# A change to a kernel

A Trainium2 kernel in raw Bass. Each change is traced through the code before it is run; then its result is given, and at the end why.

## The inputs

From the reference program:

~~~python
D_MODEL = 1024
BATCH = 1
SEQ = 256
DEPTH = 1
CHUNK = 64
MIX_WIDTH = D_MODEL
POOL_WIDTH = D_MODEL // 2
POOL_GROUPS = 4
POOL_GROUP_DIM = POOL_WIDTH // POOL_GROUPS
POOL_WINDOWS = (2, 4, 8, 16)
GDN_WIDTH = MIX_WIDTH - POOL_WIDTH
GDN_HEADS = 4
GDN_HEAD_DIM = GDN_WIDTH // GDN_HEADS
CONV_WIDTH = 4
D_FF = 4 * D_MODEL
EPS = 1e-6
IN_WIDTH = POOL_WIDTH + 4 * GDN_WIDTH + 2 * GDN_HEADS
DEPTH_2 = 2
N_MIXERS = 2
N_LAYERS_A = (DEPTH_2 + 1) // 2
N_LAYERS_B = DEPTH_2 // 2
SGU_BLOCK = 128
SGU_WIDTH = 2 * D_MODEL
SGU_GROUPS = 16
SGU_GROUP_DIM = SGU_WIDTH // SGU_GROUPS
RWKV_HEAD_DIM = 64
RWKV_HEADS = D_MODEL // RWKV_HEAD_DIM
DECAY_LORA = 64
AAA_LORA = 64
MV_LORA = 32
GATE_LORA = 128
FFN_HIDDEN = 4 * D_MODEL
RMS_EPS = 1e-6
LN_EPS = 1e-5
GN_EPS = 64e-5
_drawn_inputs = setup_inputs
def setup_inputs(seed=0):
    out = dict(first_inputs(seed))
    for name, value in second_inputs(seed + 1).items():
        if name != "x":
            out[name + "_2"] = value
    return out
def setup_inputs(seed=0):
    import zlib
    import numpy as np
    out = dict(_drawn_inputs(seed))
    spreads = {}
    factors = {'norm_mix': 2.822,
     'gdn_norm': 6.502,
     'norm_mlp': 3.088,
     'sgu_b_in_2': 4.931,
     'sgu_ln_g_2': 3.876,
     'sgu_ln_b_2': 8.0,
     'rwkv_w_lora_a_2': 8.0,
     'rwkv_w_lora_b_2': 8.0,
     'rwkv_a0_2': 5.141,
     'rwkv_ln_g_2': 5.074,
     'rwkv_ln_b_2': 8.0}
    for name, (base, spread) in spreads.items():
        noise = np.random.default_rng([zlib.crc32(name.encode()), seed]).standard_normal(out[name].shape)
        drawn = base * np.exp(spread * noise) if base else spread * noise
        out[name] = __import__('jax').numpy.asarray(drawn.astype(out[name].dtype))
    for name, factor in factors.items():
        out[name] = (out[name] * factor).astype(out[name].dtype)
    return out
~~~

## The kernel

This version passes the check below. Parts that the changes do not touch are left out, as marked.

~~~python
from contextlib import ExitStack
import concourse.bass as bass
import numpy as np
from concourse import mybir
F32 = mybir.dt.float32
F32R = mybir.dt.float32r
ALU = mybir.AluOpType
ACT = mybir.ActivationFunctionType
AX_X = mybir.AxisListType.X
P = 128
T = 256
D = 1024
KT = D // P
# ... lines 14 to 30 left out
U_SGU = U_FFN1 + 4 * FCH
U_SGO = U_SGU + 16
U_FFN2 = U_SGO + 8
U_LORA = U_FFN2 + 4 * FCH
U_RKV = U_LORA
# ... lines 36 to 50 left out
CMATS = {}
# ... lines 52 to 76 left out
        self.engine, self.semaphore, self.n = engine, semaphore, 0
    def add(self, instruction):
        instruction.then_inc(self.semaphore, 1)
        self.n += 1
        return self.n
    def settle(self, n=None):
        self.engine.wait_ge(self.semaphore, self.n if n is None else n)
# ... lines 84 to 86 left out
def build_on(ctx, nc, dram, out, last_phase):
# ... lines 88 to 92 left out
    on = {p: PHASES.index(p) <= PHASES.index(last_phase) for p in PHASES}
    n_units = {"mixer": U_FFN1, "ffn1": U_SGU, "sgu": U_FFN2, "ffn2": U_LORA, "rwkv": U_FFN3,
# ... lines 95 to 109 left out
    act_hi, act_lo = act_parts[:, 0], act_parts[:, 1]
# ... lines 111 to 119 left out
    banks = ctx.enter_context(nc.psum_tensor("banks", [P, 4096], F32))
    bank = [banks[:, 512 * b:512 * b + 512] for b in range(8)]
# ... lines 122 to 130 left out
    def vcol(name, k=0, n=1):
        a = VECS[name][0]
        return vec[:, a + k:a + k + n]
# ... lines 134 to 148 left out
    w_used = sem("unit_used")
# ... lines 150 to 162 left out
    a_hi = sem("activation_high")
# ... lines 164 to 166 left out
    sq_done = sem("squares")
    ss_done = sem("square_sums")
    r_done = sem("scales")
    x_done, x_tile = sem("residual"), sem("residual_last_but_one")
    X_MIX, X_FFN1, X_FIN, X_SGU, X_FFN2, X_RWKV, X_FFN3 = 0, 4, 8, 12, 16, 20, 24
# ... lines 172 to 188 left out
    half_copied, unit_taken, x_added = sem("half_copied"), sem("ffn_unit_taken"), sem("ffn_part_added")
    last_tile = sem("ffn_last_tile_in_psum")
    acc_ps = sem("accumulated")
    out_used = sem("output_activation_used")
    sq_folded = sem("squares_folded")
# ... lines 194 to 204 left out
    MX.sq = carve(10328, KT, T)
# ... lines 206 to 212 left out
    MX.Kd, MX.S = carve(14424, 4, P), carve(14936, 4, P)
# ... lines 214 to 235 left out
    FFN_U = [U_FFN1, U_FFN2, U_FFN3]
# ... lines 237 to 239 left out
    FB = Buffers()
    FB.r, FB.h = carve(0, 2, T), carve(512, 2, T)
    FB.sq = carve(2048, KT, T)
# ... lines 243 to 245 left out
    FB.slots = [slot_pair[:, 0], slot_pair[:, 1], slot_arena[:], slot_own[:]]
    FFN_ORDER = []
# ... lines 248 to 250 left out
    FFN_BANK = lambda m: 2 * (m % 3)
# ... lines 252 to 254 left out
    tiles_at = lambda b: banks[:, 512 * b:512 * b + 1024].rearrange("p (t n) -> p t n", t=2)[:, :, 0:T]
    FB_AT = [14336, 10248, 14336]
    FB.r2, FB.ss = [carve(o, T) for o in FB_AT], [carve(o + T, T) for o in FB_AT]
    FB.t = [[carve(o + 512 + 512 * i, 2, T) for i in range(2)] for o in FB_AT]
    SG = Buffers()
    SG.V = carve(0, CH, SGU_E)
    SG.U = carve(4096, GT, T)
    SG.sq = [carve(4096, KT, T), carve(6144, KT, T)]
    SG.ws = carve(8192, GT, P)
    SG.bv = carve(10240, SGU_E)
    SG.T = carve(12288, GT, P)
    SG.r = [carve(14336 + T * i, T) for i in range(2)]
    SG.ss = [carve(14848 + T * i, T) for i in range(2)]
    SG.g, SG.rc = sb("gating_norms", [P, KT]), sb("gating_scales", [P, CH])
    SG.y = [carve(14848 + 512 * i, 2, T) for i in range(2)]
    SG.stats = carve(15872, CH, 4, 6)
    SG.mv = carve(15920, CH, 2)
    SG.rs = carve(15924, CH, 1)
# ... lines 273 to 279 left out
    g_done, x_folded, rc_ps, u_raw = (sem(n) for n in (
        "gating_norms", "gating_squares_folded", "gating_scales_in_psum", "u_in"))
    FFN_A = [A_FFN1, A_FFN2, A_FFN3]
    FFN_X = [X_MIX, X_SGU, X_RWKV]
    FFN_XO = [X_FFN1, X_FFN2, X_FFN3]
    FFN_G = ["norm_mlp", "norm_ffn_g0", "norm_ffn_g1"]
    FFN_H = [0, 24, 40]
# ... lines 287 to 289 left out
    SQ = {"mixer": 0, "ffn1": 7, "sgu": 8, "ffn2": 10, "rwkv": 11, "ffn3": 15, "final": 16}
# ... lines 291 to 293 left out
    h_hi2, h_lo2 = (in_arena("mixer_input_" + n, o, [P, KT, T + 2], F32R) for n, o in (("high", 14368), ("low", 12296)))
    RW = Buffers()
    RW.H = carve(0, KT, T + 1)
    RW.V = carve(0, KT, T)
    RW.XS = carve(2056, KT, T)
    RW.XK = carve(10248, KT, T)
    RW.w0, RW.lb = over_hid[:, 0:D], over_hid[:, D:2 * D]
    RW.g_lb = carve(5128, D)
    RW.IP = carve(6152, KT, CH, P)
    RW.HW = carve(6152, T)
    RW.K = carve(8200, KT, T)
    RW.sq = over_act[:, 0:UNIT].rearrange("p (a b) -> p a b", b=T)
    RW.prev = [carve(4104 + T * i, T) for i in range(2)]
    RW.A = carve(10248, KT, T)
    RW.LD = carve(12296, CH, D)
    RW.R = carve(12296, KT, T)
    RW.PC = carve(14344, KT, CH, P + 1)
    RW.HG = carve(16408, T)
    RW.a = over_hid[:, :].rearrange("p (a b) -> p a b", b=T)
    RW.la_raw = arena[:, 12288:14336]
    RW.la_sc = [carve(4104 + 4096 * i, KT, 2 * P) for i in range(2)]
    RW.omm, RW.omka, RW.kk1k = carve(16664, 48), carve(16712, 8), carve(16720, 8)
    RW.pz, RW.stats, RW.mv, RW.rs = (carve(16728, 8), carve(16736, 8, 6), carve(16784, 8, 2), carve(16800, 8, 1))
    second = lambda s, h: raw[s][:, 1024 * h:1024 * h + 1024].rearrange("p (a b) -> p a b", b=P)
    small = lambda o, n: over_act[:, o:o + 8 * n].rearrange("p (a b) -> p a b", b=n)
    RW.W5, RW.X5, RW.L5 = small(0, 32), small(256, 32), small(512, 32)
    RW.W6, RW.X6, RW.L6 = small(1024, 64), small(1536, 64), small(2048, 64)
    later = lambda s, h: over_low[s][:, 1024 * h:1024 * h + 1024].rearrange("p (a b) -> p a b", b=P)
    RW.AK = [carve(14344, 8, P), later(0, 0), carve(14344, 8, P), second(3, 1)]
    RW.RK = [carve(7176, 8, P), later(1, 1), carve(7176, 8, P), second(3, 0)]
    RW.RB = [later(3, 0), later(0, 1), second(2, 0), carve(4104, 8, P)]
    RW.WTs = [small(2560, P), later(1, 0), small(2560, P), second(2, 1)]
    RW.YN = [small(3584, RN), small(3584, RN), carve(6152, 8, RN), carve(6664, 8, RN)]
    RW.RHS, RW.SA = carve(15368, 8, RN), carve(15880, 8, RN)
    RW.BON = over_act[:, 3584:4096].rearrange("p (a b) -> p a b", b=T)
    RW.tok, RW.Z = MX.qg, sb("state", [P, 2, P])
# ... lines 330 to 332 left out
    RW.DB, RW.LB, RW.WB = blocks(arena[:, 4104:5128]), blocks(arena[:, 6152:7176]), blocks(arena[:, 7176:8200])
    RW.WTB, RW.WWB = RW.DB, RW.LB
    RW.rB = RW.Z[:].rearrange("p a b -> p (a b)")
    RW.part = RW.Z[:].rearrange("p a b -> p (a b)")
    RW.KF = [RW.tok[:].rearrange("p a b -> p (a b)").rearrange("p (a b) -> p a b", b=T), carve(4104, 2, T),
             carve(4104 + 2 * T, 2, T)]
    RW.vtok = RW.XS.rearrange("p a b -> p (a b)").rearrange("p (m n) -> p m n", m=CH)
# ... lines 340 to 382 left out
    def _(sp):
# ... lines 384 to 397 left out
        def mlp(j, after_loop=lambda: None):
            up, down = ffn_v[j]
            u0 = FFN_U[j]
            if j == 2:
                sp.wait_ge(tail_ps, ps_at(3, "SA1"))
            inner(u0, up, 0)
            if j == 2:
                sp.wait_ge(tail_ps, ps_at(3, "Y"))
            inner(u0 + 1, up, 1)
            if j == 2:
                sp.wait_ge(tail_ps, ps_at(3, "Y"))
            for m in range(2, len(FFN_ORDER)):
                if m == 6 and j == 1 and on["rwkv"]:
                    load_lora_first()
                if m == len(FFN_ORDER) - 2:
                    after_loop()
                kind, *at = FFN_ORDER[m]
                if kind == "up":
                    inner(u0 + m, up, at[0])
                else:
                    q, n = at
                    inner(u0 + m, down[:, 8 * q:8 * q + 8, :], n)
        def load_sgu():
            sp.wait_ge(x_done, X_MIX + 4)
# ... lines 422 to 424 left out
        def load_lora_first():
            sp.wait_ge(x_done, X_SGU + 4)
# ... lines 427 to 478 left out
        for i, (a, b) in enumerate(OUT_TILES):
            sp.wait_ge(x_done, n_out + i + 1)
# ... lines 481 to 483 left out
    def _(pool):
        chain = Chain(pool, pool_chain)
# ... lines 486 to 497 left out
        for g in range(NPOOL):
            src = MX.pu[:, g, :]
            for d in range(g + 1):
# ... lines 501 to 504 left out
                    dst = MX.doubling[d % 2]
                    chain.add(pool.tensor_tensor(dst[:, lo:], src[:, lo:], src[:, lo - w:T + 16 - w], ALU.add))
                    src = dst
                else:
# ... lines 509 to 517 stand in the diff
                pool.wait_ge(a_hi, A_RWKV + 16 + k + 1)
                pool.wait_ge(a_lo, A_RWKV + 16 + k + 1)
                pool.tensor_scalar(RW.XS[:, k, :], RW.H[:, k, 1:T + 1], RW.omm[:, p:p + 1], None, ALU.mult)\
                    .then_inc(xs_part, 1)
            for k in range(KT):
                pool.wait_ge(xs_done, 16 + k + 1)
                pool.wait_ge(a_hi, A_RWKV + 24 + k + 1)
                pool.tensor_tensor(act_lo[:, k, :], RW.XS[:, k, :], f32(act_hi[:, k, :]), ALU.subtract)\
# ... lines 526 to 531 stand in the diff
        def high(u, i=None):
            s = u % RING
            if type(i) is int:
                u, i = u + 4 * i, None
            if i is None:
                act.wait_ge(landed[s], landed_value(u))
                if u >= RING:
                    act.wait_ge(w_used, u - RING + 1)
            else:
                act.wait_ge(landed[s], i * 16 + landed_value(u))
                act.wait_ge(w_used, i * 4 + (u - RING + 1))
            nc.scalar.activation(whi[s][:], raw[s][:], ACT.Copy).then_inc(hi_done, 1)
        def rsqrt_of_sums(dst, ps, n, eps=EPS):
            chain.add(nc.scalar.activation(dst, ps, ACT.Ln, scale=1.0 / n, bias=eps_col(eps)))
            chain.settle()
            return nc.scalar.activation(dst, dst, ACT.Exp, scale=-0.5)
# ... lines 548 to 553 left out
        for k in range(KT):
            act.wait_ge(x_in[k // 4], 16)
            nc.scalar.activation(act_hi[:, k, :], x[:, k, :], ACT.Copy, scale=vcol("norm_mix", k)).then_inc(a_hi, 1)
        def high_half(j, t):
            act.wait_ge(landed[j] if t else half_landed[j], 16)
            nc.scalar.activation(half_of(whi[j], t), half_of(raw[j], t), ACT.Copy).then_inc(hi_done if t else hi_half, 1)
        def x_squares(h):
            hs = slice(4 * h, 4 * h + 4)
            nc.scalar.activation(MX.sq[:, hs, :], x[:, hs, :], ACT.Square).then_inc(x_squared, 1)
# ... lines 563 to 570 left out
        nc.scalar.activation(wab_hi[:], MX.wab[:], ACT.Copy).then_inc(ab_col, 1)
# ... lines 572 to 581 left out
        def silu(i):
# ... lines 583 to 585 left out
            if i < 4:
                act.wait_ge(silu_done, i + 1)
                nc.scalar.activation(MX.sq[:, 2 * i:2 * i + 2, :], kq, ACT.Square).then_inc(sq_done, 1)
        def scale_of(i):
            act.wait_ge(ss_done, 2 + i)
            rsqrt_of_sums(MX.sq[:, 2 * i:2 * i + 2, :], two(bank[4 + i % 2][:]), 1.0).then_inc(r_done, 1)
        eight = lambda ap: ap.rearrange("p (a b) -> p a b", a=8)
        def take_x(n, dst, src):
            act.wait_ge(inv_x_ps, n)
            nc.scalar.activation(dst, eight(src), ACT.Copy).then_inc(inv_x, 1)
# ... lines 596 to 605 left out
        chain.add(nc.scalar.activation(s[5], s[1], ACT.Exp, scale=-1.0))
        chain.add(nc.scalar.activation(s[4][:, 0, :], vcol("a_log", 0, 4), ACT.Exp))
        chain.settle()
        chain.add(nc.scalar.activation(s[2], s[2], ACT.Exp, scale=-1.0))
# ... lines 610 to 649 left out
        for b in range(4):
            last = nc.scalar.activation(MX.WT[:, :, 32 * b:32 * b + 32],
                                        MX.E[:, :, 0:8].rearrange("p i n -> p n i"), ACT.Copy,
                                        scale=cm[:, CMATS["quads"][0] + b:CMATS["quads"][0] + b + 1])
        last.then_inc(mx_wide, 1)
        act.wait_ge(inv_d_ps, 2)
        nc.scalar.activation(MX.W6[32:64, :, 0:32], eight(bank[5][32:64, T:2 * T]), ACT.Copy).then_inc(inv_w, 1)
# ... lines 657 to 665 left out
        for m in range(CH):
            act.wait_ge(tr_ps, 2 + m)
            nc.scalar.activation(MX.Vt[:, 4 * m:4 * m + 4, :], bank[2 + m][:].rearrange("p (a b) -> p a b", a=4),
                                 ACT.Copy).then_inc(tr_done, 1)
# ... lines 670 to 674 left out
        nc.scalar.activation(MX.S[:], bank[7][:].rearrange("p (a b) -> p a b", a=4), ACT.Copy).then_inc(step_sb, 1)
        high(12)
        for g in range(NPOOL):
# ... lines 678 to 680 left out
            nc.scalar.activation(act_hi[:, g, :], two(bank[2 + g // 2][:])[:, g % 2, :], ACT.Copy,
                                 scale=vcol("pool_scale", g)).then_inc(a_hi, 1)
# ... lines 683 to 685 left out
        for h in range(2):
            act.wait_ge(step_ps, 5 + h)
            nc.scalar.activation(MX.R[:].rearrange("p (a c) b -> p a (c b)", a=4)[:, 2 * h:2 * h + 2, :],
                                 two(bank[h][:]), ACT.Square).then_inc(sq_done, 1)
        high(13)
        for h in range(2):
            act.wait_ge(ss_done, 6 + h)
            rsqrt_of_sums(MX.rko[:, 2 * h:2 * h + 2, :], two(bank[6 + h][:]), P).then_inc(r_done, 1)
        for h in range(NGDN):
            act.wait_ge(step_sb, 5 + h)
            nc.scalar.activation(act_hi[:, 4 + h, :], MX.mix[:, h, :], ACT.Copy).then_inc(a_hi, 1)
# ... lines 697 to 703 stand in the diff
                if j == 0:
                    act.wait_ge(*((out_used, k + 1) if k < KT - 1 else (w_used, u0)))
                elif j == 1:
                    if k == 0:
                        act.wait_ge(w_used, U_SGO)
                elif k in (0, 4):
                    act.wait_ge(wo_done, k // 4 + 1)
                elif k == 6:
                    act.wait_ge(w_used, u0)
                nc.scalar.activation(act_hi[:, k, :], x[:, k, :], ACT.Copy, scale=vcol(FFN_G[j], k)).then_inc(a_hi, 1)
            if j == 2:
                high(u0 + 1)
            high(u0 + 2)
            nc.scalar.activation(FB.sq[:], x[:], ACT.Square).then_inc(sq_done, 1)
            high(u0 + 3)
            def copy_half(m):
                act.wait_ge(w_used, u0 + m + 1)
                if FFN_ORDER[m][0] == "up":
                    act.wait_ge(h_sq, 16 * j + up_before(m))
                    dst = FB.r
                else:
                    d = down_before(m)
                    if d == 14:
                        act.wait_ge(x_done, FFN_XO[j] + 1)
                    elif d >= 2:
                        act.wait_ge(x_added, 12 * j + min(d - 1, 12))
                    dst = FB.t[j][d % 2]
                nc.scalar.activation(dst, halves_at(FFN_BANK(m))[:, :, 1, :], ACT.Copy).then_inc(half_copied, 1)
            def hidden_high(m):
                i = FFN_ORDER[m][1]
                act.wait_ge(h_sq, 16 * j + i + 1)
# ... lines 735 to 740 stand in the diff
                    hidden_high(m)
                if j == 1 and on["rwkv"] and m in (14, 18):
# ... lines 743 to 755 stand in the diff
                last = nc.scalar.activation(SG.sq[1][:, k, :], x[:, k, :], ACT.Square, scale=vcol("norm_final", k))
            last.then_inc(sq_done, 1)
            high(U_SGU + 3)
            act.wait_ge(ss_done, SS["sgu"] + 1)
# ... lines 760 to 762 left out
            for g in range(4):
                high(U_SGU + 4 + 2 * g)
# ... lines 765 to 768 left out
                high(U_SGU + 5 + 2 * g)
            def gated_high(q):
# ... lines 771 to 774 left out
                nc.scalar.activation(hid_hi[:, 2 * s:2 * s + 2, :], SG.y[s][:], ACT.Copy).then_inc(h_hi, 1)
            for c in range(8):
                act.wait_ge(u_raw, c + 1)
                for t in range(2):
                    nc.scalar.activation(SG.U[:, 2 * c + t, :], SG.U[:, 2 * c + t, :], ACT.Gelu,
                                         bias=vcol("b_in_u", 2 * c + t)).then_inc(u_act, 1)
                high(U_SGU + 12 + c)
# ... lines 782 to 787 left out
            log_exp()
            for q in range(1, 8):
                if q > 1:
                    gated_high(q)
# ... lines 792 to 806 stand in the diff
            def mix_part(q, k, xs):
                p = 8 * MIXES[3 + q] + k
                nc.scalar.activation(xs[:, k, :], RW.H[:, k, 1:T + 1], ACT.Copy, scale=RW.omm[:, p:p + 1])\
                    .then_inc(xs_part, 1)
            def mixed_high(q, k, xs):
# ... lines 812 to 814 left out
                elif q:
                    act.wait_ge(w_used, U_RKV + 4 * q)
                nc.scalar.activation(act_hi[:, k, :], xs[:, k, :], ACT.Copy).then_inc(a_hi, 1)
            def take_keys(c):
                act.wait_ge(w_used, U_RKV + c + 1)
                nc.scalar.activation(RW.K[:, 2 * c:2 * c + 2, :], two(bank[c % 2][:]), ACT.Copy).then_inc(k_taken, 1)
# ... lines 821 to 828 left out
            def key_scales(c):
                act.wait_ge(kn_ps, c + 1)
                ks = RW.a[:, 2 * c:2 * c + 2, :]
# ... lines 832 to 835 left out
                nc.scalar.activation(ks, ks, ACT.Exp, scale=-0.5).then_inc(kn_done, 1)
# ... lines 837 to 851 left out
            def take_values(c):
                act.wait_ge(w_used, U_RKV + 8 + c + 1)
                nc.scalar.activation(RW.V[:, 2 * c:2 * c + 2, :], two(bank[c % 2][:]), ACT.Copy).then_inc(v_taken, 1)
# ... lines 855 to 926 left out
            def take_x(q, l):
                act.wait_ge(inv_x_ps, XD + 2 * q + l + 1)
                act.wait_ge(inv_d_ps, XD + 2 * q + l - 1)
                if l == 0:
                    nc.scalar.activation(RW.X5[:], eight(bank[0][:, 0:T]), ACT.Copy).then_inc(inv_x, 1)
                else:
                    nc.scalar.activation(RW.X6[64:P, :, :], eight(bank[0][64:P, :]), ACT.Copy).then_inc(inv_x, 1)
            def take_w(q):
                act.wait_ge(inv_d_ps, XD + 2 * q + 1)
                nc.scalar.activation(RW.W6[32:64, :, 0:32], eight(bank[1][32:64, T:2 * T]), ACT.Copy).then_inc(inv_w, 1)
            def spread(dst, src, q, done):
                for b in range(4):
                    last = nc.scalar.activation(dst[:, :, 32 * b:32 * b + 32],
                                                src[:, :, 8 * q:8 * q + 8].rearrange("p i n -> p n i"), ACT.Copy,
                                                scale=cm[:, CMATS["quads"][0] + b:CMATS["quads"][0] + b + 1])
                last.then_inc(done, 1)
            def spread_w(q):
# ... lines 944 to 949 left out
                nc.scalar.activation(RW.W5[:], w, ACT.Copy).then_inc(wide_w, 1)
                for b in range(2):
                    rows = slice(32 * b, 32 * b + 32)
                    nc.scalar.activation(RW.W6[rows, :, rows], w[rows, :, :], ACT.Copy).then_inc(wide_w, 1)
# ... lines 954 to 960 left out
            def copied(p, name, dst, src):
                act.wait_ge(tail_ps, ps_at(p, name))
                nc.scalar.activation(dst, src, ACT.Copy).then_inc(tail_act, 1)
# ... lines 964 to 975 left out
            def output_high(ks):
                for k in ks:
                    act.wait_ge(out_done, k // 2 + 1)
                    nc.scalar.activation(act_hi[:, k, :], RW.R[:, k, :], ACT.Copy).then_inc(a_hi, 1)
# ... lines 980 to 985 left out
            nc.scalar.activation(RW.L6[0:64, :, :], left[0:64, :, 64:P], ACT.Copy).then_inc(l_masked, 1)
# ... lines 987 to 1018 left out
        if on["end"]:
            mlp(2)
            for c in range(3):
                act.wait_ge(x_done, X_FFN3 + c + 1)
                nc.scalar.activation(FB.sq[:, 2 * c:2 * c + 2, :], x[:, 2 * c:2 * c + 2, :], ACT.Square).then_inc(sq_done, 1)
            act.wait_ge(x_tile, 3)
            nc.scalar.activation(FB.sq[:, 6, :], x[:, 6, :], ACT.Square).then_inc(sq_done, 1)
            act.wait_ge(x_done, X_FFN3 + 4)
            nc.scalar.activation(FB.sq[:, 7, :], x[:, 7, :], ACT.Square).then_inc(sq_done, 1)
            act.wait_ge(ss_done, SS["final"] + 1)
            rsqrt_of_sums(FB.r2[2], bank[6][:, 0:T], D).then_inc(r_done, 1)
    @block.vector
    def _(dve):
        chain = Chain(dve, dve_chain)
        def low(u, i=None):
            s = u % RING
            dve.wait_ge(hi_done, u + 1 if i is None else i * 4 + (u + 1))
            nc.vector.tensor_tensor(wlo[s][:], raw[s][:], f32(whi[s][:]), ALU.subtract).then_inc(lo_done, 1)
# ... lines 1037 to 1044 left out
        nc.vector.tensor_tensor(SG.g[:], vcol("norm_final", 0, 8), vcol("norm_mix_g0", 0, 8), ALU.mult).then_inc(g_done, 1)
        for k in range(KT):
            dve.wait_ge(x_in[k // 4], 16)
            dve.wait_ge(a_hi, A_MIX + k + 1)
# ... lines 1049 to 1059 left out
        nc.vector.tensor_tensor(MX.sq[:, 0:2, :], MX.sq[:, 0:2, :], MX.sq[:, 2:4, :], ALU.add).then_inc(sq_done, 1)
# ... lines 1061 to 1252 left out
        for g in range(NPOOL):
            dve.wait_ge(a_hi, A_OUT + 2 * (g // 2) + 2)
            nc.vector.scalar_tensor_tensor(act_lo[:, g, :], two(bank[2 + g // 2][:])[:, g % 2, :], vcol("pool_scale", g),
                                           f32(act_hi[:, g, :]), ALU.mult, ALU.subtract).then_inc(a_lo, 1)
# ... lines 1257 to 1259 left out
        dve.wait_ge(sq_done, 7)
# ... lines 1261 to 1267 left out
        for h in range(NGDN):
            dve.wait_ge(a_hi, A_OUT + 4 + h + 1)
            nc.vector.tensor_tensor(act_lo[:, 4 + h, :], MX.mix[:, h, :], f32(act_hi[:, 4 + h, :]), ALU.subtract)\
                .then_inc(a_lo, 1)
        def mlp_low(j, c):
            for k in (2 * c, 2 * c + 1):
                dve.wait_ge(x_done, FFN_X[j] + c + 1)
                dve.wait_ge(a_hi, FFN_A[j] + k + 1)
                nc.vector.scalar_tensor_tensor(act_lo[:, k, :], x[:, k, :], vcol(FFN_G[j], k), f32(act_hi[:, k, :]),
                                               ALU.mult, ALU.subtract).then_inc(a_lo, 1)
        def residual(c, bk, done, count):
            dve.wait_ge(done, count + c + 1)
            xs = x[:, 2 * c:2 * c + 2, :]
            nc.vector.tensor_tensor(xs, xs, two(bank[bk][:]), ALU.add).then_inc(x_done, 1)
# ... lines 1282 to 1290 left out
        def halved(sq, dst):
            for n in (4, 2):
                chain.add(nc.vector.tensor_tensor(sq[:, 0:n, :], sq[:, 0:n, :], sq[:, n:2 * n, :], ALU.add))
                chain.settle()
            return nc.vector.tensor_tensor(dst, sq[:, 0, :], sq[:, 1, :], ALU.add)
        def gating_low(c):
            for k in (2 * c, 2 * c + 1):
                dve.wait_ge(x_done, X_FFN1 + c + 1)
                dve.wait_ge(a_hi, A_SGU + k + 1)
                nc.vector.scalar_tensor_tensor(act_lo[:, k, :], x[:, k, :], SG.g[:, k:k + 1], f32(act_hi[:, k, :]),
                                               ALU.mult, ALU.subtract).then_inc(a_lo, 1)
        def mixer_low(c):
            if c == 0:
                nc.vector.memset(f32(h_hi2[:, :, 0:1]), 0.0)
                nc.vector.memset(f32(h_lo2[:, :, 0:1]), 0.0).then_inc(h_edge, 1)
            for k in (2 * c, 2 * c + 1):
                dve.wait_ge(x_done, X_FFN2 + c + 1)
                dve.wait_ge(a_hi, A_RWKV + k + 1)
                nc.vector.scalar_tensor_tensor(h_lo2[:, k, 1:T + 1], x[:, k, :], vcol("norm_mix_g1", k),
                                               f32(h_hi2[:, k, 1:T + 1]), ALU.mult, ALU.subtract).then_inc(a_lo, 1)
        def mlp(j, after_sum=lambda c: None):
# ... lines 1312 to 1319 stand in the diff
                chain.settle()
                chain.add(nc.vector.reciprocal(FB.r2[j], FB.r2[j]))
            def add_half(m, t):
                dve.wait_ge(half_copied, 31 * j + m + 1)
                nc.vector.tensor_tensor(t, t, halves_at(FFN_BANK(m))[:, :, 0, :], ALU.add).then_inc(unit_taken, 1)
                dve.wait_ge(unit_taken, 31 * j + m + 1)
            def up_taken(m):
                add_half(m, FB.r)
                nc.vector.scalar_tensor_tensor(FB.h, FB.r, 0.0, FB.r, ALU.max, ALU.mult).then_inc(h_sq, 1)
            def hidden_low(m):
                i = FFN_ORDER[m][1]
                slot = FB.slots[i % 4]
                dve.wait_ge(h_hi, h0 + i + 1)
                nc.vector.tensor_tensor(slot[:, 1], FB.h, f32(slot[:, 0]), ALU.subtract).then_inc(h_lo, 1)
            def down_taken(m):
                q, n = FFN_ORDER[m][1:]
                t = FB.t[j][down_before(m) % 2]
                add_half(m, t)
                chain.add(nc.vector.tensor_tensor(t, t, over(FB.r2[j], 2), ALU.mult))
                if q:
                    dve.wait_ge(x_added, 12 * j + 4 * (q - 1) + n + 1)
                chain.settle()
                xs = x[:, 2 * n:2 * n + 2, :]
                nc.vector.tensor_tensor(xs, xs, t, ALU.add).then_inc(x_done if q == 3 else x_added, 1)
            for m in range(len(FFN_ORDER) - 1):
                if FFN_ORDER[m][0] == "up":
# ... lines 1346 to 1355 stand in the diff
                if j == 1 and on["rwkv"]:
                    if m in (8, 12):
                        scale_lora((m - 8) // 4)
                    elif m in (16, 20):
                        n = (m - 16) // 4
# ... lines 1361 to 1381 stand in the diff
                chain.add(nc.vector.tensor_scalar(RW.omka, vcol("k_a", 0, 8), -1.0, 1.0, ALU.mult, ALU.add))
                chain.add(nc.vector.tensor_scalar(RW.kk1k, vcol("k_k", 0, 8), 1024.0, None, ALU.mult))
                chain.settle()
                dve.wait_ge(la_in, 48)
            v = RW.la_raw.rearrange("p (k n) -> p k n", k=KT)
            for m, a, b in ((3, 0, 64), (4, 64, P), (5, P, 2 * P)):
                mu = (RW.omm[:, 8 * m:8 * m + 8], vcol("mu", 8 * m, 8))[n].rearrange("p (k n) -> p k n", n=1)
# ... lines 1389 to 1396 left out
        if on["ffn1"]:
            mlp(0, lambda c: gating_low(c) if on["sgu"] else None)
        if on["sgu"]:
            r1, r2 = SG.r
            def fold(v):
                dve.wait_ge(sq_done, SQ["sgu"] + v + 1)
                halved(SG.sq[v], SG.ss[v]).then_inc(x_folded, 1)
# ... lines 1404 to 1407 left out
            dve.wait_ge(r_done, RD["sgu"] + 1)
            dve.wait_ge(ss_done, SS["sgu"] + 2)
            chain.add(nc.vector.tensor_tensor(r2, r1, r1, ALU.mult))
            chain.settle()
            nc.vector.tensor_tensor(r2, r2, bank[7][:, 0:T], ALU.mult).then_inc(norm_done, 1)
            dve.wait_ge(r_done, RD["sgu"] + 2)
            nc.vector.tensor_tensor(r2, r2, r1, ALU.mult).then_inc(norm_done, 1)
# ... lines 1415 to 1421 left out
            def final_norm(k):
                ins = nc.vector.scalar_tensor_tensor(x[:, k, :], x[:, k, :], vcol("norm_final", k), r1, ALU.mult,
                                                     ALU.mult)
                if k % 2:
                    ins.then_inc(x_done, 1)
# ... lines 1427 to 1502 left out
            for c in range(4):
                accumulated(ACC_SGU, c, U_FFN2)
                xs = x[:, 2 * c:2 * c + 2, :]
                nc.vector.tensor_tensor(xs, xs, two(bank[2 + c][:]), ALU.add).then_inc(x_done, 1)
# ... lines 1507 to 1512 left out
        if on["rwkv"]:
            dve.wait_ge(r_done, RD["rwkv"] + 1)
# ... lines 1515 to 1521 left out
            def mixed_low(q, k, xs):
                dve.wait_ge(a_hi, A_RWKV + 8 * (q + 1) + k + 1)
# ... lines 1524 to 1526 left out
            def take_receptance(c):
                dve.wait_ge(w_used, U_RKV + 4 + c + 1)
# ... lines 1529 to 1578 left out
                nc.vector.scalar_tensor_tensor(RW.H[:, k, 1:T + 1], x[:, k, :], vcol("norm_mix_g1", k), RW.rB,
                                               ALU.mult, ALU.mult).then_inc(h_ready, 1)
# ... lines 1581 to 1708 left out
            def output_low(ks):
                for k in ks:
                    dve.wait_ge(a_hi, A_WO + k + 1)
# ... lines 1712 to 1783 left out
        if on["end"]:
# ... lines 1785 to 1790 left out
            for a, b in OUT_TILES:
                xs = x[:, a:b, :]
                nc.vector.tensor_tensor(xs, xs, over(FB.r2[2], b - a), ALU.mult).then_inc(x_done, 1)
    @block.tensor
    def _(pe):
# ... lines 1796 to 1835 left out
        def project_low_last(u, b, a0):
            s = u % RING
            h, l = (w[s][:, :].rearrange("p (k n) -> p k n", k=KT) for w in (whi, wlo))
            parts = [(k, slice(t * P, t * P + P), bank[b][:, t * T:t * T + T], t) for t in range(2) for k in range(KT)]
            pe.wait_ge(lo_done, u + 1)
            for k, cs, dst, t in parts:
                pe.wait_ge(a_hi, a0 + k + 1)
# ... lines 1843 to 1881 left out
        def input_squares():
            pe.wait_ge(const_set, 1)
            pe.wait_ge(sq_done, 1)
            sum_squares(MX.sq, 2, bank[7][:, 0:T]).then_inc(ss_done, 1)
# ... lines 1886 to 1904 left out
        def norms(i):
            pe.wait_ge(sq_done, 2 + i)
# ... lines 1907 to 2074 left out
        def mixed_out(c, ks, done=None):
# ... lines 2076 to 2089 left out
        for c in range(4):
            mixed_out(c, range(4))
            if c < 2:
                pe.wait_ge(sq_done, 6 + c)
# ... lines 2094 to 2113 left out
        def mlp(j):
            u0, h0, a0 = FFN_U[j], FFN_H[j], FFN_A[j]
            def wide(dst, l_hi, l_lo, parts, start, stop):
                nc.tensor.matmul(two(dst), l_hi, parts, start=start, stop=False, skip_group_check=True)
                return nc.tensor.matmul(dst[:, T:2 * T], l_lo, parts[:, 0, :], start=False, stop=stop,
                                        skip_group_check=True)
            def begin(m):
                q = (u0 + m) % RING
                pe.wait_ge(lo_done, u0 + m + 1)
                if m >= 3:
                    pe.wait_ge(unit_taken, 31 * j + m - 2)
                return (w[q][:, :].rearrange("p (k n) -> p k n", k=KT) for w in (whi, wlo))
            def up(m):
                h, l = begin(m)
                for t in range(2):
                    for k in range(KT):
                        if m == 0 and t == 0:
                            pe.wait_ge(a_lo, a0 + k + 1)
                        cs = slice(t * P, t * P + P)
                        ins = wide(bank[FFN_BANK(m) + t], h[:, k, cs], l[:, k, cs], act_parts[:, :, k, :],
                                   start=k == 0, stop=k == KT - 1)
# ... lines 2135 to 2151 stand in the diff
                    for k in range(KT):
                        cs, parts = slice(t * P, t * P + P), hidden_of(3, k)
                        ins = split_matmul(bank[FFN_BANK(m) + t][:, 0:T], h[:, k, cs], l[:, k, cs], parts[:, 0, :],
                                           parts[:, 1, :], start=k == 0, stop=k == KT - 1)
                    ins.then_inc(w_used if t else last_tile, 1)
            for m0 in range(0, len(FFN_ORDER), 8):
                for m in range(m0, m0 + 4):
                    up(m)
# ... lines 2160 to 2172 stand in the diff
            mlp(0)
        if on["sgu"]:
            def row_sums(q):
                if q >= 2:
                    pe.wait_ge(t_done, q - 1)
# ... lines 2178 to 2181 left out
            def square_sum(v):
                pe.wait_ge(x_folded, v + 1)
                nc.tensor.matmul(bank[6 + v][:, 0:T], ones, SG.ss[v], start=True, stop=True).then_inc(ss_done, 1)
# ... lines 2185 to 2190 left out
            for c in range(8):
# ... lines 2192 to 2194 left out
                pe.wait_ge(lo_done, u + 1)
                if g >= 2 and half == 0:
                    pe.wait_ge(v_raw, 2 * (g - 1))
                for m in range(CH):
                    ms = slice(m * P, m * P + P)
# ... lines 2200 to 2205 stand in the diff
                    if c == 2 and m == 0:
                        square_sum(1)
                    if c == 3 and m == 0:
                        scales_by_token()
# ... lines 2210 to 2243 left out
        if on["ffn2"]:
            mlp(1)
        if on["rwkv"]:
            def input_sums(c):
                pe.wait_ge(sq_done, SQ["rwkv"] + c + 1)
                for k in (2 * c, 2 * c + 1):
                    ins = nc.tensor.matmul(bank[6][:, 0:T], ones, RW.sq[:, k, :], start=k == 0, stop=k == KT - 1)
                return ins
            def small_products(k):
                pe.wait_ge(a_lo, A_RWKV + k + 1)
                for b in range(2):
                    ns = slice(b * P, b * P + P)
                    split_matmul(bank[4 + b][:, 0:T], la_hi[0][:, k, ns], la_lo[0][:, k, ns], h_hi2[:, k, 1:T + 1],
                                 h_lo2[:, k, 1:T + 1], start=k == 0, stop=k == KT - 1, skip_group_check=True)
                    ins = split_matmul(bank[4 + b][:, T:2 * T], la_hi[1][:, k, ns], la_lo[1][:, k, ns], h_hi2[:, k, 0:T],
                                       h_lo2[:, k, 0:T], start=False, stop=k == KT - 1, skip_group_check=True)
# ... lines 2260 to 2270 stand in the diff
            ins.then_inc(lora_ps, 1)
            def unit(n):
                if n >= 2:
                    pe.wait_ge((k_taken, r_taken, v_taken)[(n - 2) // 4], (n - 2) % 4 + 1)
                a0 = A_RWKV + 8 * (1 + n // 4)
                if n == 8:
                    project_low_last(U_RKV + n, n % 2, a0)
                    return
                if n % 4 < 3 or n == 11:
                    project(U_RKV + n, n % 2, a0 if n % 4 == 0 else None)
                    return
                project_by_tile(U_RKV + n, n % 2, act_used)
# ... lines 2283 to 2608 left out
        if on["end"]:
            mlp(2)
            for k in range(KT):
                pe.wait_ge(sq_done, SQ["final"] + (k // 2 + 1 if k < 6 else k - 2))
# ... lines 2613 to 2655 left out
~~~

## The check

Each version is built for the chip and then run in the instruction-level simulator with its race detector on. The run must end, and the outputs must be finite and agree with the reference within bounds. A version can fail by a data race, a semaphore race, a deadlock, NaN or inf, wrong values, a read of memory that it has not written, or a refusal by the build. The simulator fills memory that was never written with NaN and refuses most reads of bytes that still belong to an earlier tile. The race detector takes semaphore waits and drains, with what follows from them, as order. Queue order serves between TensorE's matmuls and transposes, except in the row-tile case below; on another engine it does not order a compute instruction's write after an earlier compute instruction's read, whatever the distance. It also counts as data races, when nothing orders them, two engines on one PSUM bank and 32-partition quadrant, reads included; two matmuls from different row tiles of one tiling mode into one bank and quadrant; and two Pool instructions in which different Q7 cores both read or both write the same 16 partitions, the cores being counted from each operand's start partition. A wait on an engine's compute instruction covers its earlier compute instructions. Most reads of SBUF or PSUM bytes last written under another tensor's name are refused, padding included.

## Change 1, to the kernel above

~~~diff
--- before.py
+++ after.py
@@ -509,9 +509,19 @@
                     pool.tensor_tensor(MX.box[:, g, :], src[:, 16:], src[:, 16 - w:T + 16 - w], ALU.add)\
                         .then_inc(box_sum, 1)
                     pool.wait_ge(box_sum, g + 1)
+        def fold_squares(j):
+            pool.wait_ge(sq_done, SQ[("ffn1", "ffn2", "ffn3")[j]] + 1)
+            for n in (4, 2):
+                chain.add(pool.tensor_tensor(FB.sq[:, 0:n, :], FB.sq[:, 0:n, :], FB.sq[:, n:2 * n, :], ALU.add))
+                chain.settle()
+            pool.tensor_tensor(FB.ss[j], FB.sq[:, 0, :], FB.sq[:, 1, :], ALU.add).then_inc(sq_folded, 1)
+        if on["ffn1"]:
+            fold_squares(0)
         if on["sgu"]:
             pool.wait_ge(sgu_in, 48)
             pool.memset(SG.ws[64:P, :, 0:64], 0.0).then_inc(mask_done, 1)
+        if on["ffn2"]:
+            fold_squares(1)
         if on["rwkv"]:
             for k in range(KT):
                 p = 8 * MIXES[5] + k
@@ -526,6 +536,8 @@
                     .then_inc(a_lo, 1)
             pool.wait_ge(w_used, U_WO)
             pool.memset(RW.W6[0:32, :, 32:64], 0.0).then_inc(w_corner, 1)
+        if on["end"]:
+            fold_squares(2)
     @block.scalar
     def _(act):
         chain = Chain(act, act_chain)
@@ -697,7 +709,7 @@
         if on["ffn1"]:
             high(U_OUT + 4)
             high(U_OUT + 5)
-        def mlp(j):
+        def mlp(j, next_high=lambda c: None):
             u0, xd, h0 = FFN_U[j], FFN_X[j], FFN_H[j]
             for k in range(KT):
                 act.wait_ge(x_done, xd + k // 2 + 1)
@@ -735,6 +747,8 @@
                 nc.scalar.activation(FB.slots[i % 4][:, 0], FB.h, ACT.Copy).then_inc(h_hi, 1)
             for m in range(len(FFN_ORDER) - 1):
                 copy_half(m)
+                if m == len(FFN_ORDER) - 3:
+                    next_high(0)
                 if m + 4 < len(FFN_ORDER) or (m + 4 < len(FFN_ORDER) + 2 and u0 + m + 4 < n_units):
                     high(u0 + m + 4)
                 if FFN_ORDER[m][0] == "up":
@@ -743,13 +757,35 @@
                     n = (m - 14) // 4
                     act.wait_ge(la_scaled, n + 1)
                     nc.scalar.activation(la_hi[n][:], RW.la_sc[n], ACT.Copy).then_inc(la_hi_done, 1)
+                if m == len(FFN_ORDER) - 3:
+                    next_high(1)
+            next_high(2)
+            next_high(3)
+        def gating_high(c):
+            act.wait_ge(g_done, 1)
+            act.wait_ge(x_done, X_FFN1 + c + 1)
+            for k in (2 * c, 2 * c + 1):
+                nc.scalar.activation(act_hi[:, k, :], x[:, k, :], ACT.Copy, scale=SG.g[:, k:k + 1]).then_inc(a_hi, 1)
+        def mixer_high(c):
+            def parts():
+                for k in (2 * c, 2 * c + 1):
+                    nc.scalar.activation(h_hi2[:, k, 1:T + 1], x[:, k, :], ACT.Copy, scale=vcol("norm_mix_g1", k))\
+                        .then_inc(a_hi, 1)
+            if c < 3:
+                act.wait_ge(x_done, X_FFN2 + c + 1)
+                parts()
+                nc.scalar.activation(RW.sq[:, 2 * c:2 * c + 2, :], x[:, 2 * c:2 * c + 2, :], ACT.Square)\
+                    .then_inc(sq_done, 1)
+                return
+            high(U_RKV + 2)
+            act.wait_ge(x_tile, 2)
+            nc.scalar.activation(RW.sq[:, 6, :], x[:, 6, :], ACT.Square)
+            act.wait_ge(x_done, X_FFN2 + 4)
+            nc.scalar.activation(RW.sq[:, 7, :], x[:, 7, :], ACT.Square).then_inc(sq_done, 1)
+            parts()
         if on["ffn1"]:
-            mlp(0)
+            mlp(0, gating_high if on["sgu"] else lambda c: None)
         if on["sgu"]:
-            act.wait_ge(g_done, 1)
-            for k in range(KT):
-                act.wait_ge(x_done, X_FFN1 + k // 2 + 1)
-                nc.scalar.activation(act_hi[:, k, :], x[:, k, :], ACT.Copy, scale=SG.g[:, k:k + 1]).then_inc(a_hi, 1)
             nc.scalar.activation(SG.sq[0][:], x[:], ACT.Square).then_inc(sq_done, 1)
             high(U_SGU + 2)
             for k in range(KT):
@@ -792,15 +828,8 @@
                 if q <= 4 or (q <= 6 and on["ffn2"]):
                     high(U_SGO + 3 + q)
         if on["ffn2"]:
-            mlp(1)
+            mlp(1, mixer_high if on["rwkv"] else lambda c: None)
         if on["rwkv"]:
-            for c in range(4):
-                act.wait_ge(x_done, X_FFN2 + c + 1)
-                for k in (2 * c, 2 * c + 1):
-                    nc.scalar.activation(h_hi2[:, k, 1:T + 1], x[:, k, :], ACT.Copy, scale=vcol("norm_mix_g1", k))\
-                        .then_inc(a_hi, 1)
-                nc.scalar.activation(RW.sq[:, 2 * c:2 * c + 2, :], x[:, 2 * c:2 * c + 2, :], ACT.Square).then_inc(sq_done, 1)
-            high(U_RKV + 2)
             act.wait_ge(ss_done, SS["rwkv"] + 1)
             rsqrt_of_sums(RW.rB, bank[6][:, 0:T], D).then_inc(r_done, 1)
             nc.scalar.preload_act_table_set("sigmoid_and_others")
@@ -1312,8 +1341,6 @@
             u0, h0 = FFN_U[j], FFN_H[j]
             low(u0 + 2)
             low(u0 + 3)
-            dve.wait_ge(sq_done, SQ[("ffn1", "ffn2", "ffn3")[j]] + 1)
-            halved(FB.sq, FB.ss[j]).then_inc(sq_folded, 1)
             def token_scale():
                 dve.wait_ge(ss_done, SS[("ffn1", "ffn2", "ffn3")[j]] + 1)
                 chain.add(nc.vector.tensor_scalar(FB.r2[j], bank[6][:, 0:T], 1.0 / D, EPS, ALU.mult, ALU.add))
@@ -1346,10 +1373,14 @@
                     up_taken(m)
                 else:
                     down_taken(m)
-                u = u0 + m + 3
-                if m and (m + 3 < len(FFN_ORDER) or (m + 3 < len(FFN_ORDER) + 2 and u < n_units)):
-                    low(u)
-                if FFN_ORDER[m][0] == "up":
+                up_last = FFN_ORDER[m][0] == "up" and m % 8 == 3
+                if up_last:
+                    hidden_low(m)
+                if m == len(FFN_ORDER) - 3:
+                    after_sum(0)
+                if m and (m + 3 < len(FFN_ORDER) or (m + 3 == len(FFN_ORDER) and u0 + m + 3 < n_units)):
+                    low(u0 + m + 3)
+                if FFN_ORDER[m][0] == "up" and not up_last:
                     hidden_low(m)
                 if m == 3:
                     token_scale()
@@ -1361,21 +1392,33 @@
                         dve.wait_ge(la_hi_done, n + 1)
                         nc.vector.tensor_tensor(la_lo[n][:], RW.la_sc[n], f32(la_hi[n][:]), ALU.subtract)\
                             .then_inc(la_lo_done, 1)
-            for c in range(3):
-                after_sum(c)
             t, b = FB.t[j][1], FFN_BANK(len(FFN_ORDER) - 1)
-            dve.wait_ge(x_added, 12 * j + 12)
-            dve.wait_ge(x_done, FFN_XO[j] + 2)
-            for i in range(2):
-                if i:
-                    dve.wait_ge(w_used, u0 + len(FFN_ORDER))
-                else:
-                    dve.wait_ge(last_tile, j + 1)
-                chain.add(nc.vector.tensor_tensor(t[:, i, :], tiles_at(b)[:, i, :], FB.r2[j], ALU.mult))
-                chain.settle()
-                nc.vector.tensor_tensor(x[:, 6 + i, :], x[:, 6 + i, :], t[:, i, :], ALU.add)\
-                    .then_inc(x_done if i else x_tile, 1)
-            after_sum(3)
+            def last_taken():
+                dve.wait_ge(x_added, 12 * j + 12)
+                dve.wait_ge(x_done, FFN_XO[j] + 2)
+                for i in range(2):
+                    if i:
+                        dve.wait_ge(w_used, u0 + len(FFN_ORDER))
+                    else:
+                        dve.wait_ge(last_tile, j + 1)
+                    chain.add(nc.vector.tensor_tensor(t[:, i, :], tiles_at(b)[:, i, :], FB.r2[j], ALU.mult))
+                    chain.settle()
+                    nc.vector.tensor_tensor(x[:, 6 + i, :], x[:, 6 + i, :], t[:, i, :], ALU.add)\
+                        .then_inc(x_done if i else x_tile, 1)
+            u = u0 + len(FFN_ORDER) + 1
+            if j == 1 and u < n_units:
+                low(u)
+                last_taken()
+                after_sum(1)
+                after_sum(2)
+                after_sum(3)
+            else:
+                after_sum(1)
+                after_sum(2)
+                last_taken()
+                after_sum(3)
+                if u < n_units:
+                    low(u)
         def scale_lora(n):
             if n == 0:
                 chain.add(nc.vector.tensor_scalar(RW.omm, vcol("mu", 0, 48), -1.0, 1.0, ALU.mult, ALU.add))
@@ -2135,17 +2178,15 @@
                 ins.then_inc(w_used, 1)
             def hidden_of(q, k):
                 return FB.slots[k // 2][:, :, k % 2, :]
-            def down(m, ks=range(KT)):
+            def down(m, t, ks):
                 q = FFN_ORDER[m][1]
                 h, l = begin(m)
                 pe.wait_ge(h_lo, h0 + 4 * q + ks[-1] // 2 + 1)
-                for t in range(2):
-                    for k in ks:
-                        cs = slice(t * P, t * P + P)
-                        ins = wide(bank[FFN_BANK(m) + t], h[:, k, cs], l[:, k, cs], hidden_of(q, k),
-                                   start=k == 0, stop=k == KT - 1)
-                if ks[-1] == KT - 1:
-                    ins.then_inc(w_used, 1)
+                for k in ks:
+                    cs = slice(t * P, t * P + P)
+                    ins = wide(bank[FFN_BANK(m) + t], h[:, k, cs], l[:, k, cs], hidden_of(q, k), start=k == 0,
+                               stop=k == KT - 1)
+                return ins
             def down_last(m):
                 h, l = begin(m)
                 for t in range(2):
@@ -2160,13 +2201,19 @@
                 if m0 == 0:
                     pe.wait_ge(sq_folded, j + 1)
                     nc.tensor.matmul(bank[6][:, 0:T], ones, FB.ss[j], start=True, stop=True).then_inc(ss_done, 1)
-                down(m0 + 4, range(6))
-                down(m0 + 5, range(6))
-                down(m0 + 4, range(6, KT))
-                down(m0 + 5, range(6, KT))
-                down(m0 + 6)
+                down(m0 + 4, 0, range(6))
+                down(m0 + 4, 1, range(6))
+                down(m0 + 5, 0, range(6))
+                down(m0 + 4, 0, range(6, KT))
+                down(m0 + 4, 1, range(6, KT)).then_inc(w_used, 1)
+                down(m0 + 5, 1, range(6))
+                down(m0 + 5, 0, range(6, KT))
+                down(m0 + 5, 1, range(6, KT)).then_inc(w_used, 1)
+                down(m0 + 6, 0, range(KT))
+                down(m0 + 6, 1, range(KT)).then_inc(w_used, 1)
                 if m0 + 7 < len(FFN_ORDER) - 1:
-                    down(m0 + 7)
+                    down(m0 + 7, 0, range(KT))
+                    down(m0 + 7, 1, range(KT)).then_inc(w_used, 1)
                 else:
                     down_last(m0 + 7)
         if on["ffn1"]:
@@ -2200,6 +2247,8 @@
                     for j in range(4):
                         k = 4 * half + j
                         if g == 0 and m == 0:
+                            if k == 0:
+                                pe.wait_ge(unit_taken, 31)
                             pe.wait_ge(a_lo, A_SGU + k + 1)
                         ins = split_matmul(bank[2 * (g % 2) + m][:], act_hi[:, k, ms], act_lo[:, k, ms], h[:, j, :],
                                            l[:, j, :], start=k == 0, stop=k == KT - 1)
@@ -2260,11 +2309,11 @@
                 return ins
             input_sums(0)
             input_sums(1)
+            input_sums(2)
             pe.wait_ge(la_lo_done, 2)
             pe.wait_ge(h_edge, 1)
             pe.wait_ge(x_done, X_FFN2 + 2)
             small_products(0)
-            input_sums(2)
             input_sums(3).then_inc(ss_done, 1)
             for k in range(1, KT):
                 ins = small_products(k)
~~~

### Trace

1. Hunks in order.
 - Pool: new `fold_squares(j)` does three adds on `FB.sq`, writes `FB.ss[j]`, increments `sq_folded`. It is called for j = 0, 1, 2.
 - Activation: `mlp(j, next_high)` calls `next_high(0)` after `copy_half(m)` and `next_high(1)` at the end of trip m = len-3, then 2 and 3 after the loop. `gating_high` writes `act_hi`; `mixer_high` writes `h_hi2` and `RW.sq`, and holds `high(U_RKV + 2)`.
 - Activation: the old blocks after `mlp(0)` and `mlp(1)` are removed.
 - Vector: the fold is removed. `hidden_low` moves ahead of `low` for the last up of each eight, `after_sum(0)` moves to m = len-3, and the last `low` moves to the end.
 - Tensor: `down(m, t, ks)` is split per tile in a new order. SGU gains a wait on `unit_taken` 31, and `input_sums(2)` moves forward.

2. Length of FFN_ORDER. `31 * j + m + 1` and `range(len - 1)` give 31 counted units, so len = 32. The groups are m0 = 0, 8, 16, 24, each with four ups and four downs. len-3 = 29, a down with q = 3, n = 1. Before it, m = 28 is n = 0; after it, m = 30 is n = 2 and m = 31 is n = 3. `FFN_BANK`: m=28 gives bank 2, 29 gives 4, 30 gives 0, 31 gives 2.

3. Pool fold, data. `FB.sq` is written by `activation(FB.sq[:], x[:], ACT.Square).then_inc(sq_done, 1)`. The wait is `SQ + 1`, the value the Vector fold used. Each add in the loop is followed by a settle. In place, output `sq[0:n]` equals input 0 elementwise, and input 1 is disjoint. All partitions are 0 to 127, so each core keeps to its own 16. The final add follows a settle. Operands are SBUF, legal for Pool.

4. Who wrote the `FB.ss[j]` and `FB.sq` bytes earlier? `FB.ss` sits at 14592 (j = 0, 2) and 10504 (j = 1). For j = 0 the old mixer contents there (`MX.Kd` 14424 to 14936) were last used by TensorE or Vector. The Vector engine formerly wrote after its own program position; Pool now has only `sq_done` ≥ 8. That wait stands behind Activation's wait on `x_done` X_MIX+4 = 4, since all of x was squared. `x_done` 4 comes from Vector residuals after all output products, and those follow the reads of `Kd` in the recurrence. Waits on an engine's instruction cover earlier ones, so TensorE and Vector accesses are ordered.

5. The same for j = 1, at 10504: this lies in `SG.bv` (10240 to 12288). Its Vector readers precede the Vector residual giving `x_done` X_SGU+4. Activation squares wait for that, and Pool waits for the square. For j = 2, 14592 lies in `RW.PC` or `RW.AK`; Vector and TensorE work there precedes X_RWKV+4 on dataflow. Pool's own `RW.W6` memset precedes. This closes.

6. Readers after the fold. TensorE waits `sq_folded, j + 1`, and the count is 1, 2, 3 by Pool order with dataflow. Next writer of `FB.sq` (2048 to 4096) after the first fold: `SG.V` occupies 0 to 4096 and is written by Vector after SGU products, which follow TensorE's wait on `sq_folded`. `RW.XS` at 2056 is later still. In FFN3, Activation rewrites `FB.sq[0:2]` after `x_done` X_FFN3+1. That increment is a Vector add after `FB.r2`, which came from `ss_done` and hence from the fold. Closed.

7. Does Pool order deadlock? After `fold_squares(0)` Pool waits `sgu_in` 48 and memsets `SG.ws` at 8192. The input DMA for `SG.ws` starts after `x_done` X_MIX+4, and the fold needs no later event. `fold_squares(1)` follows the SGU memset, whose result SGU uses before x exists for FFN2. The RWKV Pool work then follows. No cycle appears. `load_sgu` overwrites 8192 and above, apart from the fold's bytes; `FB.ss[0]` at 14592 is beyond the loads as far as the carves show.

8. `gating_high(0)` at m = 29 runs after `copy_half(29)`. It waits `x_done` X_FFN1+1 = 9, produced by Vector `down_taken(28)`. That needs `half_copied` 29, which is already given. For `act_hi`, TensorE's last FFN read is up 27. `copy_half(29)` waited `w_used, u0 + 30`, so those reads are finished. Then `high(u0+33)` at m = 29 satisfies m+4 = 33 < 34. `next_high(1)` waits X_FFN1+2, from `down_taken(29)`, which needs `half_copied` 30, given before. Next `copy_half(30)`: d = 14 waits `x_done` FFN_XO+1; fine.

9. Does `high(u0+33)` behind `next_high(0)` starve anyone? Vector at m = 28 ran `low(u0+31)`. At m = 29, 32 == 32 gives `low(u0+32)`, whose `high` is in Activation trip 28. Vector's `after_sum(0)` at m = 29 needs `a_hi` from `gating_high(0)`, which needs `x_done` from m = 28. Fine. At m = 30, 33 does not meet the condition, and `low(u0+33)` comes last: the order stays monotone in u.

10. For j = 0, `act_lo` is written by `after_sum(0)` after `down_taken(29)`, which waited on `half_copied` 30 and thus on `w_used` u0+30. TensorE reads of `act_lo` are therefore covered. `after_sum(1)` and `(2)` wait on `a_hi` from `gating_high(1)` and `(2)`. `gating_high(2)` needs `x_done` 11 from `down_taken(30)`, already issued. `last_taken` follows and `gating_high(3)` waits 12. No cycle.

11. SGU's first products target bank 2*(0)+0 = 0 and bank 1. The prior user of 0 and 1 is FFN m = 30, read by Activation's copy and Vector's `add_half(30)`. The added wait `unit_taken, 31` closes both. Formerly a later `a_lo` covered it. Banks 2 and 3 are g = 1 (c = 2, 3), with `lo_done` for U_SGU+2, a Vector increment after `low(u0+33)` and after `last_taken`; both tile reads finished. SGU's first uses of banks 6 and 7 wait on `x_folded`.

12. For U_SGU+1 = u0+33, `low` now follows `after_sum(3)`. TensorE c = 0 needs `low(u0+32)` and `a_lo` for k = 0 to 3; c = 1 needs u0+33. Vector does not wait on SGU products there. No deadlock.

13. j = 1: `mixer_high(c)` writes `h_hi2` at 14368 to 16432 and `RW.sq` in `over_act`. At m = 29, what lives at 14368? `FB_AT[1]` is 10248, so FFN2's `r2`, `ss` and `t` occupy 10248 to 11784; `h_lo2` is 12296 to 14360. `la_raw` is 12288 to 14336, overlapping `h_lo2`. `la_raw` is read by `scale_lora` on Vector at m = 8 and 12, long before `after_sum(0)` on Vector at m = 29. Vector settles in `down_taken` cover those reads if `chain` increments follow them. `SG.y` and `SG.stats` bytes at 14848 and on ended before `x_done` X_SGU+4.

14. `RW.sq` is `over_act[:, 0:UNIT]`, aliasing `act_parts`. Is UNIT the high part only or can it touch live low parts? Either way TensorE's last activation read is up 27, covered by `w_used` u0+30 in `copy_half(29)`. Vector's writes of `act_lo` preceded those reads through `a_lo`. The first square write on Activation follows its own earlier `act_hi` writes, also covered by `a_lo` dataflow.

15. Squares of c = 3: slot 6 carries no increment and slot 7 gives `sq_done`, covering it. Counts remain four for rwkv, 11 to 14. `x_tile` 2 is raised for j = 1 by `last_taken`. Before it Vector runs `low(u)` with u = U_FFN2+33 = U_RKV+1, whose `high` is Activation trip 29. That trip precedes `next_high(1)` and does not need `last_taken`. `high(U_RKV + 2)` waits `w_used, U_RKV + 2 - RING + 1`. With RING = 4 this is unit U_RKV-2, m = 30; TensorE reaches it freely.

16. Vector in j = 1: `last_taken` precedes `after_sum(1)`. It waits `x_added` 24, `x_done` X+2, `last_tile` 2 and `w_used`; TensorE's `down_last(31)` needs `lo_done` and `unit_taken` only. Fine. `mixer_low(0)` at m = 29 sets `h_edge` once. `x_done` reaches X_FFN2+4 before `mixer_low(3)` needs it.

17. TensorE RWKV: `input_sums(0)` writes bank 6, whose earlier reader is `token_scale` at m = 3. `sq_done` 12 follows it through `x_done`. `small_products(0)` writes banks 4 and 5, last used by m = 29; `x_done, X_FFN2 + 2` closes that. `input_sums(2)` ahead of it adds only a wait on `sq_done` 14, which needs `x_done` +3. Banks 6 and 4/5 differ, so interleaving does not disturb flags.

18. Tile split in `down`: accumulation `start=k == 0` in bank FFN_BANK(m)+t, each tile its own bank. Order is m0+4 t0,t1 (0-5), m0+5 t0, then m0+4 finished with `w_used`, m0+5 t1, finished. `begin(m0+5)` waits `unit_taken` m0+3, meaning up m0+2 was taken. Every k 0 to 7 appears once per tile. `w_used` order is preserved.

19. `hidden_low` before `low` at m = 3: `hidden_high(3)` on Activation follows `high(u0+7)`, which waits `w_used` u0+4, given by up(3). TensorE then waits `h_lo` for i = 3, and `low(u0+6)` follows on Vector. `down(m0+5)` needs `lo_done` u0+6, issued at m = 2; m0+6 needs u0+7, issued after `hidden_low`. Activation's `copy_half(4)` needs `w_used` u0+5, which needs h_lo i = 3, given without it. No cycle. `FB.h` is read by Vector before the next up rewrites it.

20. FFN3: `u = u0+33` is compared with n_units, so no `low` is issued past the end if the units stop at u0+32. Activation's default `next_high` does nothing. The final squares are unchanged.

21. Slots at the end of j = 0 and j = 1: `slot_arena` and `slot_pair` are read until m = 31. `h_hi2` begins at 14368, and FFN1/FFN3's 14336 area is unused in j = 1. The line placing `slot_arena` is left out; the carves printed do not locate it. It was live in `down_last` while `h_hi2` halves 0 to 2 were written before too, since the old Activation block wrote c = 0 after X_FFN2+1, so no new byte becomes exposed.

22. Forecast: the riskiest new accesses are SGU's early write of bank 0, closed by `pe.wait_ge(unit_taken, 31)`, and Pool's in-place fold, closed by `chain.settle()` and `sq_folded`. All followed orders close, so a pass is expected, with some residue in unseen carves.

Verdict before the run: it passes the check (chance of passing: 77 in 100).

### Result

The version passed the check. It also gave the right result on a Trainium2 chip.

## Why change 1 passed

A near version failed with a data race:

~~~text
PsumBankConflict: PSUM bank conflict (core 0): PE WRITE(banks) and the earlier DVE READ(banks) both use PSUM bank 0, partitions 0-31, and nothing orders them: the earlier instruction is DVE instruction #345 and engine PE is only synchronized with DVE instructions through #344.
Prior Instruction I-2746 : DVE TensorTensor wait:S[half_copied]>=31 out=[dt.float32@sb_arena_set+14848:[[16896, 128], [1, 512]]] in=[dt.float32@sb_arena_set+14848:[[16896, 128], [1, 512]], dt.float32@banks_set:[[4096, 128], [512, 2], [1, 256]]] op=AluOpType.add  update:S[ffn_unit_taken]++1
[cut]
~~~

From that version to this one:

~~~diff
--- before.py
+++ after.py
@@ -2248,4 +2248,6 @@
                         k = 4 * half + j
                         if g == 0 and m == 0:
+                            if k == 0:
+                                pe.wait_ge(unit_taken, 31)
                             pe.wait_ge(a_lo, A_SGU + k + 1)
                         ins = split_matmul(bank[2 * (g % 2) + m][:], act_hi[:, k, ms], act_lo[:, k, ms], h[:, j, :],
~~~

The place most easily broken is SGU's first product into bank 0. The change moves `after_sum(0)` to trip 29, so `gating_low(0)` raises its `a_lo` counts before `add_half(30, t)` is issued. `FFN_BANK(30)` is 2 * (30 % 3) = 0, and that add reads banks 0 and 1.

TensorE's other waits before the first product do not reach it. The `lo_done` of unit U_SGU comes from `low(u0 + 32)` in trip 29, and `begin(31)` asks for `unit_taken` 29 only. Before this change the first `a_lo` came after the whole loop and covered the add.

The line `pe.wait_ge(unit_taken, 31)` now restores the order, since `add_half(30, t)` is the increment to 31.

The near version lacks only that line and its guard `if k == 0:`. Its message names DVE #345, waiting `S[half_copied]>=31` and updating `S[ffn_unit_taken]`, which is `add_half(30, t)`. TensorE was synchronized through #344, likely `low(u0 + 32)`.

The deciding rule is that two engines on one bank and 32-partition quadrant need an order. The check, the message and the Trainium skill's page "PSUM — Partial Sum Buffer" all state it. The page makes it a hardware error on trn2; the near version's chip behaviour is not run.

The trace in hindsight. The forecast was right. Step 11 decided it: bank 0, the add of m = 30, and the wait at 31. Step 8's "X_FFN1+1 = 9" is false: X_FFN1 is 4, so 5. Step 10's "`x_done` 11" is 7 and its "waits 12" is 8. Step 15's "rwkv, 11 to 14" is false: the base is 11, so the counts are 12 to 15. None of these alters an order.

Steps 4, 5, 14, 20 and 21 rested partly on left-out lines: earlier users of the fold's bytes, `UNIT`, `n_units` and the place of `slot_arena`. Step 15's value of `RING` was a guess. The pass settles these doubts for the simulator, and the chip's output was right as well.

To carry over. When a producer's increment is moved ahead of other work on its engine, list every PSUM bank whose reader the consumer's wait used to cover by position. Check that a printed wait still reaches the last such reader before the bank's first new write.
